# A change to a kernel

A Trainium2 kernel in raw Bass. Each change is traced through the code before it is run; then its result is given, and at the end why.

## The inputs

From the reference program:

~~~python
D_MODEL = 2048
BATCH = 1
SEQ = 256
DEPTH = 1
MIX_WIDTH = D_MODEL
MLA_WIDTH = D_MODEL // 2
HGRN_WIDTH = MIX_WIDTH - MLA_WIDTH
MLA_HEADS = 8
MLA_V_DIM = MLA_WIDTH // MLA_HEADS
MLA_NOPE_DIM = 128
MLA_ROPE_DIM = 64
MLA_Q_RANK = D_MODEL // 4
MLA_KV_RANK = D_MODEL // 8
ROPE_BASE = 10000.0
Q_BLOCK = 128
HGRN_HEADS = 8
HGRN_KEY_DIM = 128
HGRN_VAL_DIM = HGRN_WIDTH // HGRN_HEADS
HGRN_QK_WIDTH = HGRN_HEADS * HGRN_KEY_DIM
HGRN_CHUNK = 64
D_FF = 4 * D_MODEL
NORM_EPS = 1e-6
N_MOD = 6
IN_WIDTH = MLA_Q_RANK + MLA_KV_RANK + MLA_ROPE_DIM + 3 * HGRN_QK_WIDTH + 2 * HGRN_WIDTH
GRID_W = 64
WIN_R = 8
WIN_C = 16
ATTN_HEADS = 8
HEAD_DIM = 128
D_ATTN = ATTN_HEADS * HEAD_DIM
D_CONV = D_MODEL // 2
CONV_WIDTH = 31
CONV_PAD = CONV_WIDTH // 2
D_FF_2 = -(-8 * D_MODEL // (3 * 256)) * 256
EPS = 1e-6
IN_SPLITS = [D_ATTN, D_ATTN, D_ATTN, D_CONV, D_CONV, D_MODEL, D_MODEL]
N_IN = sum(IN_SPLITS)
_drawn_inputs = setup_inputs
def setup_inputs(seed=0):
    out = dict(first_inputs(seed))
    for name, value in second_inputs(seed + 1).items():
        if name != "x":
            out[name + "_2"] = value
    return out
def setup_inputs(seed=0):
    import zlib
    import numpy as np
    out = dict(_drawn_inputs(seed))
    spreads = {}
    factors = {'post_mix_g': 2.77,
     'pre_mlp_g': 2.831,
     'post_mlp_g': 2.819,
     'q_norm_g': 8.0,
     'kv_norm_g': 5.683,
     'hgrn_norm_g': 12.739,
     'hgrn_lb_logits_fwd': 3.093,
     'hgrn_lb_logits_bwd': 3.414,
     'rpb_2': 2.677,
     'conv_ln_b_2': 3.74,
     'b_dw_2': 2.782}
    for name, (base, spread) in spreads.items():
        noise = np.random.default_rng([zlib.crc32(name.encode()), seed]).standard_normal(out[name].shape)
        drawn = base * np.exp(spread * noise) if base else spread * noise
        out[name] = __import__('jax').numpy.asarray(drawn.astype(out[name].dtype))
    for name, factor in factors.items():
        out[name] = (out[name] * factor).astype(out[name].dtype)
    return out
~~~

## The kernel

This version passes the check below. Parts that the changes do not touch are left out, as marked.

~~~python
from contextlib import ExitStack
import numpy as np
import concourse.bass as bass
from concourse import mybir
F32 = mybir.dt.float32
F32R = mybir.dt.float32r
I32 = mybir.dt.int32
U8 = mybir.dt.uint8
ALU = mybir.AluOpType
ACT = mybir.ActivationFunctionType
AX = mybir.AxisListType
P = 128
T = 256
D = 2048
DT = D // P
HEADS = 8
KT = 4
CW = 256
NK = 2
NW = 512
SLOTS = 4
MW = 1024
# ... lines 23 to 28 left out
EPS = 1e-6
# ... lines 30 to 40 left out
ROUND_TAPS = 10, 4, 17
# ... lines 42 to 59 left out
    half = ROPE // 2
# ... lines 61 to 84 left out
    def __init__(self, w, act, row_tile=0, row_tiles=DT, col0=0, width=CW, tiles=(0, P), out=None,
                 kind="plain", step=CW, tmp=None):
        self.w, self.act, self.row_tile, self.row_tiles = w, act, row_tile, row_tiles
        self.col0, self.width, self.tiles, self.out, self.kind = col0, width, tiles, out, kind
        self.step, self.tmp = step, tmp
        self.by_token = kind.startswith("tokens")
        depth = NK if self.by_token else KT
        self.chunks = [(k, min(depth, row_tiles - k)) for k in range(0, row_tiles, depth)]
class Phase:
    def __init__(self, name, iters, body, side=(), outer=False):
        self.name, self.iters, self.body, self.side = name, iters, body, list(side)
        self.chunks = [(b, k0, kn) for b, (lin, _, _) in enumerate(body) for k0, kn in lin.chunks]
        if outer:
            self.chunks.sort(key=lambda c: c[1])
        self.n_chunks = len(self.chunks)
        self.n_panels = len(body)
        self.slot_uses = [sum(j % SLOTS == s for j in range(self.n_chunks)) for s in range(SLOTS)]
# ... lines 102 to 105 left out
    for ph in phases:
        ph.piece0 = pieces
        assert ph.iters == 1 or len(ph.side) % MOD_SLOTS == 0
        pieces += len(ph.side) * ph.iters
def plan(phases, uses):
    chunks, uses, panels, extras, halves = 0, list(uses), 0, 0, 0
    last = [None] * SLOTS
    for ph in phases:
        ph.chunk0, ph.use0, ph.panel0, ph.extra0, ph.half0 = chunks, list(uses), panels, extras, halves
        ph.last_before = list(last)
        for s in range(SLOTS):
            uses[s] += ph.slot_uses[s] * ph.iters
        ph.n_extra = sum(EXTRA[lin.kind] for lin, _, _ in ph.body)
# ... lines 119 to 126 left out
def build(nc, d, out):
    ctx = ExitStack()
    with ctx:
        at = [-(-nc.sbuf_base // 32) * 32]
        SBUF_END = nc.sbuf_usable_end
        def place(name, shape, dt, offset=None):
            size = int(np.prod(shape[1:])) * {F32: 4, F32R: 4, I32: 4, U8: 1}[dt]
            size = -(-size // 32) * 32
            if offset is None:
                offset = at[0]
                at[0] += size
            assert offset + size <= SBUF_END, (name, offset, size)
            return nc.alloc_sbuf_tensor_at(name, shape, dt, offset=offset)
# ... lines 140 to 147 left out
        x_tok = place("x_tok", [P, 2, D], F32)
# ... lines 149 to 160 left out
        lb = place("lb", [P, 4, HEADS], F32)
        ring = place("ring", [P, 4, T], F32)
        rstd = place("rstd", [P, T], F32)
# ... lines 164 to 176 stand in the diff
        ident = consts[:, C_IDENT:C_IDENT + P]
        v_rows = place("v_rows", [P, V_TILES, P], F32, big + 2 * D * 4)
        masks_i = place("masks_i", [P, 2 * len(LEVELS) * P // 2], I32, big + (2 * D + V_TILES * P) * 4)
        xh_0 = place("xh_0", [P, 2, D], F32, big + 24 * size_tile)
        x_turned = place("x_turned", [P, DT, T], F32, big + 48 * size_tile)
        mod_acc_2 = place("mod_acc_2", [P, 2, MW], F32, big + 48 * size_tile)
        mod_acc = place("mod_acc", [P, 2, MW], F32, big + 64 * size_tile)
        mod_w = place("mod_w", [P, MOD_SLOTS, MW], F32, big + 72 * size_tile)
        scale_row = mod_acc[0:1, 1, 0:NW]
# ... lines 186 to 235 left out
        y_4 = place("y_4", [P, 2, D], F32, acts_at)
        row_4 = place("row_4", [P, D], F32, big + 2 * (D_FF2 // P) * size_tile)
# ... lines 238 to 253 left out
        w_or = lin(d["w_out"][0], acts[:, HEADS:], row_tile=HEADS, row_tiles=HEADS, width=NW, step=NW,
                   kind="tokens_add")
# ... lines 256 to 265 left out
        out_2 = lin(d["w_out_2"][0], acts, width=NW, step=NW, kind="tokens")
# ... lines 267 to 295 left out
        by_name = {ph.name: ph for ph in phases}
# ... lines 297 to 301 left out
        summed = sem("summed")
# ... lines 303 to 306 left out
        side_products = sem("side_products")
        mod_mm = sem("mod_mm")
        mods_done = sem("mods_done")
# ... lines 310 to 313 left out
        def freed(ph, it, j, first):
            if j >= SLOTS:
                return chunk_seq(ph, it, j - SLOTS) + 1
            if first:
# ... lines 318 to 323 stand in the diff
            return ph.piece0 + it * len(ph.side) + n
        def pieces_at(ph, j):
            return [(n, *piece) for n, (at_chunk, *piece) in enumerate(ph.side) if at_chunk == j]
        def side_all(name):
            ph = by_name[name]
            return ph.piece0 + len(ph.side) * ph.iters
# ... lines 330 to 342 left out
        def summed_all(name):
            ph = by_name[name]
            return ph.panel0 + ph.n_panels * ph.iters
# ... lines 346 to 352 left out
        class Count:
            def __init__(self, sem_, base=0):
                self.sem, self.base = sem_, base
# ... lines 356 to 360 left out
        def count(name, steps):
            if name not in shared:
                shared[name] = [sem(name), 0]
            c = Count(*shared[name])
            shared[name][1] += steps
            return c
        class Split:
            def __init__(self, src, tiles, dst):
                self.src, self.tiles, self.dst = src, tiles, dst
                self.hi = count("split_hi", tiles // 2)
                self.lo = count("split_lo", tiles // 2)
        class Attention:
            def __init__(self, v, v_tok, prob, prob_t, dst, scale, bias=None, lag=1):
                self.dst = dst
                self.lag = lag
                self.v, self.v_tok, self.prob, self.prob_t = v, v_tok, prob, prob_t
                self.scale, self.bias = scale, bias
                self.v_turned = count("att_v_turned", UNITS)
                self.v_moved = count("att_v_moved", 4)
                self.scores = count("att_scores", UNITS)
                self.biased = count("att_biased", UNITS if bias is not None else 0)
                self.maxed = count("att_maxed", 2 * UNITS)
                self.exped = count("att_exped", UNITS)
                self.inverted = count("att_inverted", UNITS)
                self.normed = count("att_normed", UNITS)
                self.turned = count("att_turned", UNITS)
                self.moved = count("att_moved", UNITS)
                self.out = count("att_out", HEADS)
# ... lines 389 to 396 stand in the diff
                self.first_half = count("first_half", 1)
                self.half_added = count("y_half_added", 1 if partial else 0)
                self.squared = count("y_squared", 8)
# ... lines 400 to 409 stand in the diff
                self.ring = count("h_ring", DT if shift else 0)
                self.hi = count("h_high", DT)
                self.lo = count("h_low", DT)
        row_3_landed, row_4_landed = sem("row_3_landed"), sem("row_4_landed")
        t_1 = Turn(xh_0, gains, (mods, 0), x_turned, 1)
        att1 = Attention(kv1[:, :, 1, :], v1_tok, prob1, prob1_t, att_out, MLA_SCALE, lag=2)
        o_1 = Tokens(y_1, row_1, gate_col, True)
        t_2 = Turn(xh_1, gains, (mods, 3 * DT))
        o_2 = Tokens(y_2, row_2, gate_col, True)
        t_3 = Turn(y_2, column("mix_pre_g_2", 0, DT))
        att2 = Attention(None, v2_tok, prob2, prob2_t, heads_2, NA_SCALE, bias, lag=2)
        s_conv = Split(zc, HEADS, acts[:, HEADS:2 * HEADS])
# ... lines 422 to 430 stand in the diff
            sem, ("const_set", "cols_turned", "cols_moved", "x_parked"))
        x_loads = sem("x_loads")
# ... lines 433 to 455 left out
        def _(sp):
            sp.dma_start(consts[:, :], d["consts"]).then_inc(loads, 16)
            for dst, src in vector_loads(d, v_rows, early=True):
                sp.dma_start(dst, src).then_inc(loads, 16)
# ... lines 460 to 474 left out
            def chunk(ph, it, j, first):
# ... lines 476 to 480 left out
                row = (lin_.row_tile + k0) * P
                panel = p0 + it * stride
                src = lin_.w[row:row + kn * P, bass.ds(panel * lin_.step + lin_.col0, lin_.width)]
                slot = j % SLOTS
                to = wide[0][:, slot, 0:kn, 0:lin_.width] if lin_.by_token else w_raw[:, slot, 0:kn, 0:lin_.width]
# ... lines 486 to 518 left out
            for g in range(8):
                half, quarter = divmod(g, 4)
                cut = slice(quarter * NW, (quarter + 1) * NW)
# ... lines 522 to 525 left out
        def _(pool):
            pool.dma_start(masks_i[:, :], d["masks"]).then_inc(late_loads, 16)
            for dst, src in vector_loads(d, v_rows, early=False):
                pool.dma_start(dst, src).then_inc(late_loads, 16)
            pool.dma_start(pos_i[ROPE:P, :],
                           d["positions"][0:1, :].to_broadcast([ROPE, T])).then_inc(pos_landed, 16)
            pool.wait_ge(summed, summed_all("down_1"))
            pool.wait_ge(*t_3.turned(DT))
            for r in range(GRID_ROWS):
                for i in range(GRID_ROWS):
                    src = bass.AP(d["rpb_2"].tensor,
# ... lines 537 to 540 left out
                    pool.wait_ge(chunk_used, chunk_seq(by_name["in_c"], pair // 4, 2 * (pair % 4)) + 1)
                    pool.dma_start(bias[rows, r // 2, :, i, :], src).then_inc(bias_landed, 16)
            pool.wait_ge(ln_norm, 2 * HEADS)
            pool.dma_start(row_3[:, :], d["mix_post_g_2"][0:1, :].to_broadcast([P, D])).then_inc(row_3_landed, 16)
            pool.wait_ge(extra, extra_all("gate_up"))
            pool.dma_start(row_4[:, :], d["ffn_post_g_2"][0:1, :].to_broadcast([P, D])).then_inc(row_4_landed, 16)
        @block.tensor
        def _(pe):
            def panel(ph, it, b, first):
                lin_ = ph.body[b][0]
                seq, pair = panel_seq(ph, it, b), bank_pair(ph, b)
                if not (first and ph.panel0 + b < 2):
                    pe.wait_ge(summed, seq - 1)
                ids = chunk_ids(ph, b)
                for j in ids:
# ... lines 556 to 565 stand in the diff
                            lo = w_lo[:, slot, k, c:c + P]
                            bank = 2 * pair + n
                            pe.matmul(ps[:, bank, :], hi, lin_.act[:, kk, :, :], start=at_first,
                                      stop=False, skip_group_check=True)
                            mm = pe.matmul(ps[:, bank, 0:T], lo, lin_.act[:, kk, 0, :], start=False,
# ... lines 571 to 573 left out
            def token_chunk(ph, j, halves=(0, 1)):
# ... lines 575 to 577 left out
                if halves[0] == 0:
# ... lines 579 to 676 left out
            def beside(ph, j, first):
# ... lines 678 to 680 left out
                if ph.name == "in_f":
                    if j < 5:
                        rotate(j)
                    if j == 9:
                        pe.wait_ge(rot_done, 15)
                        pe.wait_ge(summed, summed_all("ukv"))
# ... lines 687 to 691 left out
                    if j in (31, 32):
                        pe.wait_ge(*att1.lo(HEADS))
                        pe.wait_ge(side_products, ph.piece0 + 17)
                        sum_mods(mod_acc_2, [j - 31], 5)
                    if j == 47:
                        pe.wait_ge(side_products, side_all("in_f"))
                        sum_mods(mod_acc, [0, 1])
                if ph.name in ("in_hg", "w_oa"):
                    hgrn_step(j if ph.name == "in_hg" else by_name["in_hg"].n_chunks + j)
                if ph.name == "w_or" and j == 3:
# ... lines 702 to 711 stand in the diff
                if ph.name == "down_0" and j == 10:
                    pe.wait_ge(gate_ready, 2)
                    spread_row(o_2)
                if ph.name == "in_v2" and j % 2 == 1 and j < 13:
                    bias_step((j + 3) // 2)
                if ph.name == "in_g" and j == 8:
                    pe.wait_ge(summed, summed_all("in_v2"))
                if ph.name == "in_g" and j % 3 == 2 and (j + 1) // 3 < ATT_STEPS:
                    attention_step(att2, scores_2, (j + 1) // 3)
                if ph.name in turns and first and j < 2:
                    turn(turns[ph.name], range(4 * j + 8, 4 * j + 12))
# ... lines 723 to 732 left out
            def sum_mods(acc, groups, bank=4):
                for g in groups:
                    for i in range(8):
                        mm = pe.matmul(ps[:, bank, 8 * g + i:8 * g + i + 1], acc[:, g, i * P:(i + 1) * P],
                                       ones[:, 0:1], start=True, stop=True)
                    mm.then_inc(mod_mm, 1)
# ... lines 739 to 863 left out
            def level_step(step):
# ... lines 865 to 868 left out
                kk, qq = ((kf, hq), (kb, qb))[way]
# ... lines 870 to 876 left out
            def off_diagonal():
                pe.wait_ge(level_selected, N_STEPS)
                pe.wait_ge(level_updated, 3 * N_STEPS)
                for way in range(2):
                    kk, qq = ((kf, hq), (kb, qb))[way]
                    for h in range(HEADS):
                        s, t = (0, P) if way == 0 else (P, 0)
                        pe.matmul(ps[:, 4 + 2 * way + h // 4, (h % 4) * P:(h % 4 + 1) * P],
                                  kk[:, h, s:s + P], qq[:, h, t:t + P], start=True, stop=True).then_inc(off_mm, 1)
# ... lines 886 to 901 left out
            def spread_heads():
                pe.wait_ge(*ho_stat(3))
                pe.wait_ge(ho_moved, 4)
                for h in range(HEADS):
                    mm = pe.matmul(ps[:, 4 + h // 2, (h % 2) * T:(h % 2 + 1) * T],
                                   consts[0:HEADS, C_IDENT + h:C_IDENT + h + 1].to_broadcast([HEADS, P]),
                                   rstd_h, start=True, stop=True)
# ... lines 909 to 917 stand in the diff
            def before_in_v2():
                pe.wait_ge(bias_landed, 16 * GRID_ROWS ** 2)
# ... lines 920 to 951 left out
        def _(act):
# ... lines 953 to 987 left out
            def token_squares(ph, b):
# ... lines 989 to 991 left out
                if kind in ("tokens_raw", "tokens_part"):
                    cut = slice(p0 * lin_.step, p0 * lin_.step + lin_.width)
                    o = lin_.out[:, :, cut] if kind == "tokens_raw" else by_tokens[ph.name].y[:, :, cut]
                    if seq:
                        act.wait_ge(summed, seq)
                    act.copy(o, ps[:, bank:bank + 2, 0:lin_.width]).then_inc(summed, 1)
                    if ph.name == "in_s" and b < 2:
                        act.wait_ge(summed, seq + 1)
# ... lines 1000 to 1004 left out
                if kind == "tokens_add":
                    act.wait_ge(summed, panel_seq(ph, 0, b) + 1)
                for half in range(2):
                    if b or half:
                        act.wait_ge(*o.squared(2 * b + half))
                    if kind == "tokens":
                        if half == 1:
                            act.wait_ge(*o.weighed(b + 1))
# ... lines 1013 to 1020 stand in the diff
                    if b or half:
                        act.wait_ge(lat_squared, 2 * b + half)
                    act.activation(square[:, 0:rank], tok[:, half, 0:rank], ACT.Square,
                                   accum_out=lat_root[:, b, half:half + 1]).then_inc(lat_squared, 1)
# ... lines 1025 to 1027 left out
            def latent_scale():
                act.wait_ge(lat_stat, 4)
                for b, (tok, rank) in enumerate(((q_tok, Q_RANK), (kv_tok, KV_RANK))):
                    for half in range(2):
                        act.activation(tok[:, half, 0:rank], tok[:, half, 0:rank], ACT.Identity,
                                       scale=lat_root[:, b, half:half + 1]).then_inc(lat_scaled, 1)
            def latent_high():
                act.wait_ge(lat_turned, 1)
                for k in LATENT_ORDER:
                    src = ps[:, k % 4, k // 4 * T:(k // 4 + 1) * T]
                    if k == 6:
                        act.copy(kr[ROPE:P, :], src[ROPE:P]).then_inc(kr_moved, 1)
                    else:
                        act.activation(lat[:, k, 0, :], src, ACT.Identity, scale=latent_gain(k)).then_inc(lat_hi, 1)
            def keep_row(o):
                for i in range(4):
                    act.wait_ge(*o.row_mm(1))
                    act.copy(o.row[:, i * NW:(i + 1) * NW], ps[:, 4 + i, :]).then_inc(o.row_moved.sem, 1)
            def pieces():
                for i in range(8):
                    quarter, half = divmod(i, 2)
                    yield i, half, slice(quarter * NW, (quarter + 1) * NW)
            def turn_norm(t):
                for i, half, cut in pieces():
                    if i:
                        act.wait_ge(*t.squared(i))
                    act.activation(square, x_tok[:, half, cut], ACT.Square,
                                   accum_out=x_sums[:, half, i // 2:i // 2 + 1]).then_inc(t.squared.sem, 1)
                root(x_root[:, :], t.stat)
                act.wait_ge(*t.stat(3))
                for i, half, cut in sorted(pieces(), key=lambda p: p[1]):
                    act.activation(t.xh[:, half, cut], x_tok[:, half, cut], ACT.Identity,
                                   scale=x_root[:, half:half + 1]).then_inc(t.scaled.sem, 1)
# ... lines 1061 to 1066 stand in the diff
                    else:
                        act.wait_ge(*o.half_added(1))
                    src = o.y[:, half, b * NW:(b + 1) * NW]
                else:
                    if half:
                        act.wait_ge(chunk_used, chunk_seq(ph, 0, ph.n_chunks - 1) + 1)
                    else:
                        act.wait_ge(*o.first_half(1))
# ... lines 1075 to 1090 stand in the diff
            def turn_high(t, tiles):
                for k in tiles:
                    if t.shift is not None:
                        act.wait_ge(*t.ring(k + 1))
                        act.copy(acts[:, k, 0, :], ring[:, k % 4, :]).then_inc(t.hi.sem, 1)
                    else:
                        act.wait_ge(*t.turned((k | 1) + 1))
                        act.activation(acts[:, k, 0, :], ps[:, 4 + k // 2 % 4, k % 2 * T:(k % 2 + 1) * T], ACT.Identity,
                                       scale=t.gain[:, k:k + 1]).then_inc(t.hi.sem, 1)
            def root(ap, stat, half=0):
                act.wait_ge(*stat(3 * half + 1))
                act.activation(ap, ap, ACT.Sqrt).then_inc(stat.sem, 1)
            def split_tiles(s, first, end):
                for k in range(first, end, 2):
                    act.copy(s.dst[:, k:k + 2, 0, :], s.src[:, k:k + 2, :]).then_inc(s.hi.sem, 1)
# ... lines 1106 to 1110 left out
            def attention_step(a, u):
                if u < UNITS:
# ... lines 1113 to 1115 left out
                    src = ps[:, 4 + u % 2, 0:T] if a.bias is None else a.prob[:, u % 2, :]
                    act.activation(a.prob[:, u % 2, :], src, ACT.Exp, bias=small[:, u, 1:2],
                                   scale=a.scale if a.bias is None else 1.0,
                                   accum_out=small[:, u, 2:3]).then_inc(a.exped.sem, 1)
# ... lines 1120 to 1231 left out
            def hgrn_step(g):
# ... lines 1233 to 1237 left out
                if g == 22:
# ... lines 1239 to 1242 left out
                    act.wait_ge(summed, summed_all("in_hg"))
                    act.activation(hb[:, :, :], hg[:, :, :], ACT.Sigmoid).then_inc(hg_sig, 1)
                if g == 24:
                    flat = qb[:].rearrange("p h t -> p (h t)")
                    squared = kf[:].rearrange("p h t -> p (h t)")
                    for i in range(4):
                        cut = slice(i * 512, (i + 1) * 512)
                        act.wait_ge(ho_mm, 2 * i + 2)
                        act.copy(flat[:, cut], ps[:, 4 + i, :]).then_inc(ho_moved, 1)
                        act.wait_ge(ho_moved, i + 1)
                        act.activation(squared[:, cut], flat[:, cut], ACT.Square).then_inc(ho_sq, 1)
                if g == 26:
                    root(rstd_h, ho_stat)
                if g == 29:
                    for i in range(2):
                        heads = slice(4 * i, 4 * i + 4)
                        act.wait_ge(h_out, 2 * i + 2)
                        act.copy(acts[:, HEADS + 4 * i:HEADS + 4 * i + 4, 0, :], qb[:, heads, :]).then_inc(h_hi, 1)
# ... lines 1261 to 1285 stand in the diff
                for half in range(2):
                    square_last(o, ph, half)
                    root(y_root[:, half:half + 1], o.stat, half)
            def gate_z():
                act.wait_ge(summed, summed_all("in_c"))
                act.activation(cb[:, 0:4, :], cb[:, 0:4, :], ACT.Sigmoid).then_inc(cb_sig, 1)
            def before_att_o():
                act.wait_ge(summed, summed_all("in_g"))
# ... lines 1294 to 1298 left out
            boundaries = {"up_0": (o_1, t_2), "in_c": (o_2, t_3), "gate_up": (o_3, t_4)}
# ... lines 1300 to 1307 left out
        def _(dve):
            count = [0]
            def link(ins):
                ins.then_inc(dve_chain, 1)
                count[0] += 1
                dve.wait_ge(dve_chain, count[0])
            def remainder(ph, it, j):
# ... lines 1315 to 1317 left out
                cut = (slice(None), slot, slice(0, kn), slice(0, lin_.width))
                raw, high, low = wide if lin_.by_token else (w_raw, w_hi, w_lo)
                dve.tensor_tensor(low[cut], raw[cut], high[cut].bitcast(F32), ALU.subtract).then_inc(lo_ready, 1)
# ... lines 1321 to 1325 left out
            def beside(ph, it, j, first):
# ... lines 1327 to 1331 left out
                if ph.name == "in_f":
# ... lines 1333 to 1336 left out
                    if j == 36:
                        take_mods(2, 4, 5)
                        gate_gain("post_mix_g", 2)
# ... lines 1340 to 1348 stand in the diff
                if ph.name in ("in_hg", "w_oa"):
                    hgrn_step(j if ph.name == "in_hg" else by_name["in_hg"].n_chunks + j)
                if ph.name == "in_v2" and j % 2 == 1:
# ... lines 1352 to 1360 left out
                if ph.name in ("in_qk", "in_v2", "in_g"):
                    round_ = ("in_qk", "in_v2", "in_g").index(ph.name)
                    taps, before = ROUND_TAPS[round_], sum(ROUND_TAPS[:round_])
# ... lines 1364 to 1368 left out
            def modulation(ph, it, first, n, section, r, i):
# ... lines 1370 to 1376 left out
                else:
                    dve.wait_ge(side_products, piece_seq(ph, it, n) - 1)
                    ins = dve.scalar_tensor_tensor(acc, mod_w[:, slot, :], c, acc, ALU.mult, ALU.add)
                ins.then_inc(side_products, 1)
            def convolution(tile, n, done):
                tap = (PAD, *range(PAD), *range(PAD + 1, TAPS))[n]
                shift = tap - PAD
                to, end = max(0, -shift), min(T, T - shift)
# ... lines 1385 to 1390 left out
                else:
                    dve.wait_ge(conv_step, done)
                    ins = dve.scalar_tensor_tensor(o, z_, w, o, ALU.mult, ALU.add)
                ins.then_inc(conv_step, 1)
            def evict(ph, it, b, first):
# ... lines 1396 to 1418 left out
                elif lin_.kind == "gated_add":
# ... lines 1420 to 1422 left out
                    dve.tensor_tensor(o, o, tmp, ALU.add).then_inc(extra, 1)
# ... lines 1424 to 1437 left out
            def token_evict(ph, b):
# ... lines 1439 to 1444 left out
                cut, bank = slice(b * NW, (b + 1) * NW), 2 * bank_pair(ph, b)
                dve.wait_ge(chunk_used, chunk_seq(ph, 0, chunk_ids(ph, b)[-1]) + 1)
                if kind == "tokens_add":
                    dve.tensor_tensor(o.y[:, :, cut], o.y[:, :, cut], ps[:, bank:bank + 2, :],
# ... lines 1449 to 1454 stand in the diff
                    dve.tensor_tensor(o.y[:, 1, cut], ps[:, bank + 1, :], o.row[:, cut],
                                      ALU.mult).then_inc(o.weighed.sem, 1)
# ... lines 1457 to 1462 stand in the diff
                    dve.wait_ge(*o.row_ready)
                dve.wait_ge(*o.squared(2 * b + 2))
# ... lines 1465 to 1474 stand in the diff
                dve.tensor_scalar(ap[:, half:half + 1], ap[:, half:half + 1], 1.0 / D, EPS, ALU.mult,
                                  ALU.add).then_inc(stat.sem, 1)
            def half_inverse(ap, stat, half):
                dve.wait_ge(*stat(3 * half + 2))
                dve.reciprocal(ap[:, half:half + 1], ap[:, half:half + 1]).then_inc(stat.sem, 1)
                dve.wait_ge(*stat(3 * half + 3))
            def add_last(o, ph, half):
                b = ph.n_panels - 1
                if o.partial:
# ... lines 1484 to 1487 left out
                    y = o.y[:, half, b * NW:(b + 1) * NW]
                    ins = dve.tensor_tensor(y, y, ps[:, 2 * bank_pair(ph, b) + half, :], ALU.add)
                    ins.then_inc(*((summed, 1) if half else (o.half_added.sem, 1)))
            def weigh_last(o, ph, half):
                b = ph.n_panels - 1
# ... lines 1493 to 1518 stand in the diff
                        tile, c0 = t.shift
                        if k >= 4:
                            dve.wait_ge(*t.lo(k - 3))
                        dve.wait_ge(*t.turned((k | 1) + 1))
                        src = ps[:, 4 + k // 2 % 4, k % 2 * T:(k % 2 + 1) * T]
                        dve.tensor_scalar(ring[:, k % 4, :], src, t.gain[:, k:k + 1],
                                          tile[:, c0 + k:c0 + k + 1], ALU.mult, ALU.add).then_inc(t.ring.sem, 1)
                    if k >= 2:
                        n = k - 2
                        dve.wait_ge(*t.hi(n + 1 if t.shift else (n | 1) + 1))
                        hi = acts[:, n, 0, :].bitcast(F32)
                        if t.shift is not None:
                            ins = dve.tensor_tensor(acts[:, n, 1, :], ring[:, n % 4, :], hi, ALU.subtract)
                        else:
                            src = ps[:, 4 + n // 2 % 4, n % 2 * T:(n % 2 + 1) * T]
                            ins = dve.scalar_tensor_tensor(acts[:, n, 1, :], src,
                                                           t.gain[:, n:n + 1], hi, ALU.mult, ALU.subtract)
                        ins.then_inc(t.lo.sem, 1)
                dve.wait_ge(*t.lo(DT))
# ... lines 1538 to 1571 stand in the diff
                    dve.wait_ge(*o.squared(7 + half))
                    half_root(y_sums, y_root, o.stat, half)
                    weigh_last(o, ph, half)
                    half_inverse(y_root, o.stat, half)
                    residual(o, ph, o.y, half)
            def invert_root(ap, stat):
                dve.wait_ge(*stat(2))
                dve.reciprocal(ap, ap).then_inc(stat.sem, 1)
                dve.wait_ge(*stat(3))
            def latent_norm():
                dve.wait_ge(lat_squared, 4)
                for b, rank in enumerate((Q_RANK, KV_RANK)):
                    dve.tensor_scalar(lat_root[:, b, :], lat_root[:, b, :], 1.0 / rank, EPS, ALU.mult,
                                      ALU.add).then_inc(lat_stat, 1)
# ... lines 1586 to 1594 left out
            def scale_gain(name, scale):
                link(dve.scalar_tensor_tensor(gains[:, :], mods[:, scale * DT:(scale + 1) * DT], 1.0,
                                              column(name, 0, DT), ALU.add, ALU.mult))
# ... lines 1598 to 1605 left out
            def attention_step(a, u):
                if u < UNITS:
                    dve.wait_ge(*a.scores(u + 1))
                    src = ps[:, 4 + u % 2, 0:T]
                    if a.bias is not None:
# ... lines 1611 to 1618 left out
                        src = a.prob[:, u % 2, :]
# ... lines 1620 to 1671 left out
            def take_mods(groups, before, bank=4):
                dve.wait_ge(mod_mm, before + groups)
                at_ = 8 * before
                dve.tensor_tensor(mods[:, at_:at_ + 8 * groups], ps[:, bank, 0:8 * groups],
                                  column("b_mod", at_, 8 * groups), ALU.add).then_inc(mods_done, groups)
                dve.wait_ge(mods_done, before + groups)
# ... lines 1678 to 1700 left out
            def shift_piece(block, p):
# ... lines 1702 to 1707 left out
                for k in range(2):
# ... lines 1709 to 1711 left out
                    else:
                        dve.wait_ge(shift_used, 2 * n + k)
                        ins = dve.scalar_tensor_tensor(acc, w, c, acc, ALU.mult, ALU.add)
# ... lines 1715 to 1912 left out
    before = None
    for ph, after in zip(phases, [*phases[1:], None]):
        last = len(ph.body) - 1
# ... lines 1916 to 1919 left out
        before = (ph, ph.iters - 1, last, ph.iters == 1)
# ... lines 1921 to 1924 left out
        src = d[name].rearrange("a (r p) -> (a r) p", p=P) if name != "w_dw_2" else \
# ... lines 1926 to 1954 left out
~~~

## The check

Each version is built for the chip and then run in the instruction-level simulator with its race detector on. The run must end, and the outputs must be finite and agree with the reference within bounds. A version can fail by a data race, a semaphore race, a deadlock, NaN or inf, wrong values, a read of memory that it has not written, or a refusal by the build. The simulator fills memory that was never written with NaN and refuses most reads of bytes that still belong to an earlier tile. The race detector takes semaphore waits and drains, with what follows from them, as order. Queue order serves between TensorE's matmuls and transposes, except in the row-tile case below; on another engine it does not order a compute instruction's write after an earlier compute instruction's read, whatever the distance. It also counts as data races, when nothing orders them, two engines on one PSUM bank and 32-partition quadrant, reads included; two matmuls from different row tiles of one tiling mode into one bank and quadrant; and two Pool instructions in which different Q7 cores both read or both write the same 16 partitions, the cores being counted from each operand's start partition. A wait on an engine's compute instruction covers its earlier compute instructions. Most reads of SBUF or PSUM bytes last written under another tensor's name are refused, padding included.

## Change 1, to the kernel above

~~~diff
--- before.py
+++ after.py
@@ -164,13 +164,15 @@
         rstd_h = rstd[0:HEADS, :]
         small = place("small", [P, 16, 4], F32)
         spare = place("spare", [P, 2], F32)
-        y_last = ring[:, 2:4, :].rearrange("p k t -> p (k t)")
         square = ring[:, 0:2, :].rearrange("p k t -> p (k t)")
         gate_col = place("gate_col", [P, DT], F32)
         lat_root = place("lat_root", [P, 2, 2], F32)
         y_sums = place("y_sums", [P, 2, D // NW], F32)
         x_sums = place("x_sums", [P, 2, D // NW], F32)
         y_root = place("y_root", [P, 2], F32)
+        mean_x = place("mean_x", [P, 2], F32)
+        parts = place("parts", [P, 2, 2, D // NW], F32)
+        whole = place("whole", [P, 2, 2], F32)
         x_root = place("x_root", [P, 2], F32)
         size_tile = T * 4
         ps = ctx.enter_context(nc.psum_tensor("ps", [P, 8, 512], F32))
@@ -318,6 +320,7 @@
                 before = ph.last_before[j % SLOTS]
                 return None if before is None else before + 1
             return chunk_seq(ph, it - 1, max(i for i in range(ph.n_chunks) if i % SLOTS == j % SLOTS)) + 1
+        IDLE_BANK = 2 * ((by_name["w_or"].panel0 + 2) % 2)
         def panel_seq(ph, it, b):
             return ph.panel0 + it * ph.n_panels + b
         def piece_seq(ph, it, n):
@@ -389,8 +392,8 @@
                 self.hi = count("att_hi", HEADS)
                 self.lo = count("att_lo", HEADS)
         class Tokens:
-            def __init__(self, y, row, gain=None, partial=False, row_landed=None):
-                self.y, self.row, self.gain, self.partial = y, row, gain, partial
+            def __init__(self, y, row, gain=None, partial=False, row_landed=None, stream=True):
+                self.y, self.row, self.gain, self.partial, self.stream = y, row, gain, partial, stream
                 self.row_mm = count("row_mm", 1 if row_landed is None else 0)
                 self.row_moved = count("row_moved", 4 if row_landed is None else 0)
                 self.row_ready = self.row_moved(4) if row_landed is None else (row_landed, 16)
@@ -400,10 +403,12 @@
                 self.weighed = count("y_weighed", 5 if partial else 4)
                 self.stat = count("y_stat", 6)
                 self.added = count("x_added", 8)
+                self.crossed = count("y_crossed", 8 if stream else 0)
+                self.power = count("w_squared", 8 if stream else 0)
         class Turn:
             def __init__(self, xh, gain, shift=None, parked=None, halves=2):
                 self.xh, self.gain, self.shift, self.parked = xh, gain, shift, parked
-                self.squared = count("x_squared", 8)
+                self.squared = count("x_squared", 8 if halves == 1 else 0)
                 self.stat = count("x_stat", 3 * halves)
                 self.scaled = count("xh_scaled", 8)
                 self.turned = count("xh_turned", DT)
@@ -422,9 +427,19 @@
         s_merged = Split(gate2, DT, acts)
         o_3 = Tokens(y_3, row_3, row_landed=row_3_landed)
         t_4 = Turn(y_3, column("ffn_pre_g_2", 0, DT))
-        o_4 = Tokens(y_4, row_4, row_landed=row_4_landed)
+        o_4 = Tokens(y_4, row_4, row_landed=row_4_landed, stream=False)
         last_of = {"w_or": o_1, "down_1": o_2, "out_2": o_3, "down_2": o_4}
         by_tokens = {"w_oa": o_1, "w_or": o_1, "down_0": o_2, "down_1": o_2, "out_2": o_3, "down_2": o_4}
+        ADDED = (0, 0), (0, 1), (1, 0), (1, 1), (0, 2), (1, 2), (0, 3), (1, 3)
+        def y_last(o, half):
+            return o.row[:, half * NW:(half + 1) * NW]
+        def weighed_at(o, b, half):
+            ph = by_name["out_2"]
+            if b < D // NW - 1:
+                return (summed, panel_seq(ph, 0, b) + 1) if half == 0 else o.weighed(b + 1)
+            return o.weighed(4) if half == 0 else (summed, summed_all("out_2"))
+        def added_at(o, half, quarter):
+            return o.added(ADDED.index((half, quarter)) + 1 if o.stream else 4 * half + quarter + 1)
         dve_chain = sem("dve_chain")
         loads = sem("loads")
         const_set, cols_turned, cols_moved, x_parked = map(
@@ -556,10 +571,12 @@
                     _, k0, kn = ph.chunks[j]
                     slot = j % SLOTS
                     pe.wait_ge(lo_ready, chunk_seq(ph, it, j) + 1)
-                    if first and b == 0 and ph.name in ready:
+                    if first and b == 0 and ph.name in ready and ph.name not in turns:
                         pe.wait_ge(*ready[ph.name](k0 + kn))
                     for k in range(kn):
                         kk = k0 + k
+                        if first and b == 0 and ph.name in turns:
+                            pe.wait_ge(*ready[ph.name](kk + 1))
                         at_first, at_last = j == ids[0] and k == 0, j == ids[-1] and k == kn - 1
                         for n, c in enumerate(lin_.tiles):
                             hi = w_hi[:, slot, k, c:c + P]
@@ -702,10 +719,6 @@
                     pe.wait_ge(gate_ready, 1)
                     pe.wait_ge(h_out, 2)
                     spread_row(o_1)
-                if ph.name == "w_or" and j in (10, 11):
-                    pe.wait_ge(side_products, side_all("w_or"))
-                    pe.wait_ge(*o_1.row_moved(4))
-                    sum_mods(mod_acc, [j - 10])
                 if ph.name == "down_0" and j in (1, 2):
                     pe.wait_ge(side_products, side_all("up_0"))
                     sum_mods(mod_acc, [j - 1])
@@ -909,9 +922,12 @@
                     if h % 4 == 3:
                         mm.then_inc(ho_sum, 1)
             def before_up_0():
-                pe.wait_ge(mods_done, 10)
+                pe.wait_ge(side_products, side_all("w_or"))
+                pe.wait_ge(summed, summed_all("w_or") - 1)
+                sum_mods(mod_acc, [0, 1], IDLE_BANK)
                 turn_first(t_2)
                 turn(t_2, range(8))
+                pe.wait_ge(mods_done, 10)
             def before_in_c():
                 turn_first(t_3)
                 turn(t_3, range(8))
@@ -1013,8 +1029,30 @@
                         src = ps[:, 2 * bank_pair(ph, b) + half, :]
                     else:
                         src = o.y[:, half, b * NW:(b + 1) * NW]
+                    if o.stream and b >= 2 and half == 0 and o.partial:
+                        act.wait_ge(*o.power(2 * (b - 1)))
+                    if o.stream and b >= 1 and not o.partial:
+                        act.wait_ge(*o.power(2 * (b - 1) + half))
                     act.activation(square, src, ACT.Square,
                                    accum_out=y_sums[:, half, b:b + 1]).then_inc(o.squared.sem, 1)
+                    if o.stream and b and not o.partial:
+                        weighed_square(o, b - 1, half)
+                if o.stream and b and o.partial:
+                    weighed_square(o, b - 1, 0)
+                    weighed_square(o, b - 1, 1)
+            def weighed_square(o, b, half, after=None):
+                last = b == D // NW - 1
+                act.wait_ge(*o.squared(after if after is not None else 2 * b + 4 if o.partial else 2 * b + 3 + half))
+                if 2 * b + half:
+                    act.wait_ge(*o.power(2 * b + half))
+                if o.partial:
+                    act.wait_ge(*o.weighed(4 + half if last else b + 1))
+                    src = y_last(o, half) if last else o.y[:, half, b * NW:(b + 1) * NW]
+                else:
+                    act.wait_ge(*weighed_at(o, b, half))
+                    src = o.y[:, half, b * NW:(b + 1) * NW]
+                act.activation(square, src, ACT.Square, scale=D ** -0.5,
+                               accum_out=parts[:, half, 1, b:b + 1]).then_inc(o.power.sem, 1)
             def latent_squares(b):
                 tok, rank = ((q_tok, Q_RANK), (kv_tok, KV_RANK))[b]
                 for half in range(2):
@@ -1061,6 +1099,8 @@
             def square_last(o, ph, half):
                 b = ph.n_panels - 1
                 act.wait_ge(*o.squared(2 * b + half))
+                if o.stream:
+                    act.wait_ge(*o.power(7 if half else 5))
                 if o.partial:
                     if half:
                         act.wait_ge(summed, panel_seq(ph, 0, b) + 1)
@@ -1075,16 +1115,9 @@
                     src = ps[:, 2 * bank_pair(ph, b) + half, :]
                 act.activation(square, src, ACT.Square,
                                accum_out=y_sums[:, half, b:b + 1]).then_inc(o.squared.sem, 1)
-            def square_stream(o, t, half):
-                for quarter in range(4):
-                    n = 4 * half + quarter
-                    act.wait_ge(*o.added(n + 1))
-                    if quarter:
-                        act.wait_ge(*t.squared(n))
-                    act.activation(square, x_tok[:, half, quarter * NW:(quarter + 1) * NW], ACT.Square,
-                                   accum_out=x_sums[:, half, quarter:quarter + 1]).then_inc(t.squared.sem, 1)
-            def scale_half(t, half, quarter):
+            def scale_half(o, t, half, quarter):
                 act.wait_ge(*t.stat(3 * half + 3))
+                act.wait_ge(*added_at(o, half, quarter))
                 cut = slice(quarter * NW, (quarter + 1) * NW)
                 act.activation(t.xh[:, half, cut], x_tok[:, half, cut], ACT.Identity,
                                scale=x_root[:, half:half + 1]).then_inc(t.scaled.sem, 1)
@@ -1261,25 +1294,26 @@
             def load_root():
                 act.activation(spare[:, 1:2], spare[:, 0:1], ACT.Sqrt)
             def boundary(o, t, before, ph):
+                weighed_square(o, 2, 0, 6)
                 square_last(o, before, 0)
                 root(y_root[:, 0:1], o.stat, 0)
+                weighed_square(o, 2, 1, 7)
+                weighed_square(o, 3, 0, 7)
+                root(x_root[:, 0:1], t.stat, 0)
+                scale_half(o, t, 0, 0)
+                scale_half(o, t, 0, 1)
+                square_last(o, before, 1)
+                weighed_square(o, 3, 1, 8)
+                root(y_root[:, 1:2], o.stat, 1)
                 round_chunk(ph, 0, 0, True)
-                square_stream(o, t, 0)
-                act.wait_ge(*t.squared(4))
-                square_last(o, before, 1)
-                root(x_root[:, 0:1], t.stat, 0)
-                root(y_root[:, 1:2], o.stat, 1)
-                scale_half(t, 0, 0)
-                scale_half(t, 0, 1)
-                square_stream(o, t, 1)
                 root(x_root[:, 1:2], t.stat, 1)
-                scale_half(t, 1, 0)
-                scale_half(t, 1, 1)
+                scale_half(o, t, 1, 0)
+                scale_half(o, t, 1, 1)
                 turn_high(t, range(4))
                 for quarter in range(1, 4):
                     if quarter > 1:
-                        scale_half(t, 0, quarter)
-                        scale_half(t, 1, quarter)
+                        scale_half(o, t, 0, quarter)
+                        scale_half(o, t, 1, quarter)
                     round_chunk(ph, 0, quarter, True)
                     turn_high(t, range(4 * quarter, 4 * quarter + 4))
             def finish(o, ph):
@@ -1340,9 +1374,6 @@
                     forget_step(j)
                 if ph.name == "in_hg" and j == 0:
                     take_mods(2, 6)
-                if ph.name == "w_or" and j == 15:
-                    take_mods(2, 8)
-                    scale_gain("pre_mlp_g", 4)
                 if ph.name == "down_0" and j == 7:
                     take_mods(2, 10)
                     gate_gain("post_mlp_g", 5)
@@ -1449,6 +1480,8 @@
                                       ALU.add).then_inc(summed, 1)
                     if b:
                         weigh(o, b - 1)
+                        cross(o, b - 1, 0)
+                        cross(o, b - 1, 1)
                 else:
                     if b == 0:
                         dve.wait_ge(*o.row_ready)
@@ -1457,6 +1490,9 @@
                     dve.wait_ge(*o.squared(2 * b + 1))
                     dve.tensor_tensor(o.y[:, 0, cut], ps[:, bank, :], o.row[:, cut],
                                       ALU.mult).then_inc(summed, 1)
+                    if o.stream:
+                        cross(o, b, 0)
+                        cross(o, b, 1)
             def weigh(o, b):
                 cut = slice(b * NW, (b + 1) * NW)
                 if b == 0:
@@ -1465,10 +1501,36 @@
                 dve.tensor_tensor(o.y[:, :, cut], o.y[:, :, cut],
                                   o.row[:, cut].rearrange("p (o n) -> p o n", o=1).to_broadcast([P, 2, NW]),
                                   ALU.mult).then_inc(o.weighed.sem, 1)
+            def cross(o, b, half):
+                last = b == D // NW - 1
+                if o is o_1 and b == 0 and half == 0:
+                    dve.wait_ge(x_loads, 64)
+                if 2 * b + half:
+                    dve.wait_ge(*o.crossed(2 * b + half))
+                if o.partial:
+                    dve.wait_ge(*o.weighed(4 + half if last else b + 1))
+                    w = y_last(o, half) if last else o.y[:, half, b * NW:(b + 1) * NW]
+                else:
+                    dve.wait_ge(*weighed_at(o, b, half))
+                    w = o.y[:, half, b * NW:(b + 1) * NW]
+                dve.scalar_tensor_tensor(o.row[:, min(b, 2) * NW:(min(b, 2) + 1) * NW], w, 2.0 / D, x_tok[:, half, b * NW:(b + 1) * NW], ALU.mult,
+                                         ALU.mult, accum_out=parts[:, half, 0, b:b + 1]).then_inc(o.crossed.sem, 1)
+            def stream_root(o, t, half):
+                r = y_root[:, half:half + 1]
+                dve.wait_ge(*o.crossed(7 + half))
+                dve.wait_ge(*o.power(7 + half))
+                link(dve.tensor_reduce(whole[:, half, :], parts[:, half, :, :], AX.X, ALU.add))
+                link(dve.tensor_scalar(whole[:, half, 1:2], whole[:, half, 1:2], r, whole[:, half, 0:1],
+                                       ALU.mult, ALU.add))
+                link(dve.tensor_scalar(mean_x[:, half:half + 1], whole[:, half, 1:2], r, mean_x[:, half:half + 1],
+                                       ALU.mult, ALU.add))
+                dve.tensor_scalar(x_root[:, half:half + 1], mean_x[:, half:half + 1], 0.0, EPS, ALU.max,
+                                  ALU.add).then_inc(t.stat.sem, 1)
             def inverse_root(sums, ap, stat, squared):
                 dve.wait_ge(*squared(8))
-                link(dve.tensor_reduce(ap, sums[:, :, :], AX.X, ALU.add))
-                dve.tensor_scalar(ap, ap, 1.0 / D, EPS, ALU.mult, ALU.add).then_inc(stat.sem, 1)
+                link(dve.tensor_reduce(mean_x[:, :], sums[:, :, :], AX.X, ALU.add))
+                link(dve.tensor_scalar(mean_x[:, :], mean_x[:, :], 1.0 / D, None, ALU.mult))
+                dve.tensor_scalar(ap, mean_x[:, :], EPS, None, ALU.add).then_inc(stat.sem, 1)
                 invert_root(ap, stat)
             def half_root(sums, ap, stat, half):
                 link(dve.tensor_reduce(ap[:, half:half + 1], sums[:, half, :], AX.X, ALU.add))
@@ -1493,26 +1555,28 @@
                 y, row = o.y[:, half, b * NW:(b + 1) * NW], o.row[:, b * NW:(b + 1) * NW]
                 if o.partial:
                     if half:
-                        dve.wait_ge(*o.added(4))
                         dve.wait_ge(summed, panel_seq(ph, 0, b) + 1)
                     else:
                         dve.wait_ge(*o.half_added(1))
-                    dve.tensor_tensor(y_last, y, row, ALU.mult).then_inc(o.weighed.sem, 1)
+                    dve.tensor_tensor(y_last(o, half), y, row, ALU.mult).then_inc(o.weighed.sem, 1)
                 else:
                     ins = dve.tensor_tensor(y, ps[:, 2 * bank_pair(ph, b) + half, :], row, ALU.mult)
                     ins.then_inc(*((summed, 1) if half else (o.weighed.sem, 1)))
-            def residual(o, ph, to, half):
+            def residual(o, ph, to, half, quarters=range(4)):
                 if o.partial or not half:
                     dve.wait_ge(*o.weighed(4 + half))
                 else:
                     dve.wait_ge(summed, summed_all(ph.name))
-                for quarter in range(4):
+                for quarter in quarters:
                     cut = slice(quarter * NW, (quarter + 1) * NW)
-                    y = y_last if o.partial and quarter == 3 else o.y[:, half, cut]
+                    y = y_last(o, half) if o.partial and quarter == 3 else o.y[:, half, cut]
                     dve.scalar_tensor_tensor(to[:, half, cut], y, y_root[:, half:half + 1],
                                              x_tok[:, half, cut], ALU.mult, ALU.add).then_inc(o.added.sem, 1)
-            def turn_low(t, ph):
+            def turn_low(o, t, before, ph):
                 for k in range(DT + 2):
+                    if k in (2, 6):
+                        residual(o, before, x_tok, 0, [2 + k // 4])
+                        residual(o, before, x_tok, 1, [2 + k // 4])
                     if k in (6, 10, 14):
                         remainder(ph, 0, k // 4)
                     if t.shift is not None and k < DT:
@@ -1538,34 +1602,39 @@
             def boundary(o, t, before, ph):
                 if o.partial:
                     weigh(o, 2)
+                    cross(o, 2, 0)
                 add_last(o, before, 0)
                 if o.partial:
                     weigh_last(o, before, 0)
+                    cross(o, 2, 1)
                 dve.wait_ge(*o.squared(7))
                 half_root(y_sums, y_root, o.stat, 0)
                 if not o.partial:
                     weigh_last(o, before, 0)
+                cross(o, 3, 0)
                 half_inverse(y_root, o.stat, 0)
-                if ph.name == "up_0":
-                    dve.wait_ge(x_loads, 64)
-                residual(o, before, x_tok, 0)
+                residual(o, before, x_tok, 0, [0])
+                stream_root(o, t, 0)
+                residual(o, before, x_tok, 0, [1])
+                half_inverse(x_root, t.stat, 0)
                 add_last(o, before, 1)
                 if o.partial:
                     weigh_last(o, before, 1)
-                dve.wait_ge(*t.squared(4))
-                half_root(x_sums, x_root, t.stat, 0)
                 dve.wait_ge(*o.squared(8))
                 half_root(y_sums, y_root, o.stat, 1)
-                half_inverse(x_root, t.stat, 0)
                 if not o.partial:
                     weigh_last(o, before, 1)
+                cross(o, 3, 1)
                 half_inverse(y_root, o.stat, 1)
-                residual(o, before, x_tok, 1)
+                stream_root(o, t, 1)
+                residual(o, before, x_tok, 1, [0])
+                half_inverse(x_root, t.stat, 1)
+                residual(o, before, x_tok, 1, [1])
+                if ph.name == "up_0":
+                    take_mods(2, 8, IDLE_BANK)
+                    scale_gain("pre_mlp_g", 4)
                 remainder(ph, 0, 0)
-                dve.wait_ge(*t.squared(8))
-                half_root(x_sums, x_root, t.stat, 1)
-                half_inverse(x_root, t.stat, 1)
-                turn_low(t, ph)
+                turn_low(o, t, before, ph)
             def finish(o, ph):
                 for half in range(2):
                     add_last(o, ph, half)
~~~

### Trace

1. Inventory, in diff order.
- `y_last` leaves `ring[:, 2:4]`. `mean_x`, `parts` and `whole` are added (32 + 64 + 32 bytes per partition).
- `IDLE_BANK` names the pair of w_or panel 2.
- `Tokens` gains `stream`, `crossed` and `power`; `x_squared` counts only for one-half turns. `y_last(o, half)` now lies in `o.row`. `ADDED`, `weighed_at` and `added_at` are new.
- PE waits `ready` per tile in turn phases. `sum_mods` for groups 8 and 9 moves to `before_up_0`, in IDLE_BANK.
- ACT adds `weighed_square`, drops `square_stream` and reorders `boundary`.
- DVE moves `take_mods(2, 8)`, adds `cross` and `stream_root`, and splits `residual`.

2. Is the algebra right? x' = x + r·w, so mean x'² = mean x² + r·(2/D)Σwx + r²·Σw²/D. `cross` accumulates w·(2/D)·x into `parts[..., 0, b]`. `weighed_square` uses `scale=D ** -0.5`, giving w²/D in `parts[..., 1, b]`. `whole` is [P, 2] per half from [P, 2, 4] reduced over X. The two scalar ops then form `w1*r + w0` and `that*r + mean_x`, in fp32 SBUF with fp32 pointer scalars. Each is in `link`, as the Trainium skill's Vector engine page demands for a same-engine read after write. `mean_x` is first written by `inverse_root` as sum/D for t_1. Its caller is left out.

3. ACT's partial sequence (o_1, o_2), with `square` rewritten each time.
- Panel 0: squared 1, 2.
- Panel 1: squared 3, 4; `weighed_square(0,0)` waits squared(4), weighed(1) → power 1; (0,1) waits power(1) → 2.
- Panel 2: half 0 waits power(2); squared 5, 6; powers 3, 4.
- Boundary: (2,0,6) waits squared(6), power(4), weighed(3) → 5. `square_last(0)` waits power(5) → squared 7. (2,1,7) → 6. (3,0,7) waits weighed(4) → 7. `square_last(1)` waits power(7) → squared 8. (3,1,8) waits weighed(5) → 8.
Every rewrite of `square` is preceded by a wait on the previous writer.

4. The non-partial sequence (o_3). b=1, half 0: power(0), squared 3, then (0,0) waits squared(3) and summed of panel 0 → power 1. Half 1 waits power(1), squared 4, then (0,1) waits weighed(1) → 2. b=2 gives powers 3 and 4. The boundary waits weighed(3), weighed(4) and finally `summed_all("out_2")`. All are produced by DVE instructions ahead of any DVE wait on these powers.

5. Does `cross` destroy row data still needed? It writes row block min(b, 2). Blocks 0 and 1 are overwritten after weigh(0) and weigh(1), through weighed(b+1). For o_3, cross(b,0) waits summed, issued after the half-1 product that also read the block; a wait on an engine's compute instruction covers its earlier compute instructions. Block 3 is never overwritten, so `weigh_last` reads a sound row for both halves. `y_last(o,0)` takes block 0 after cross(2,0) waited crossed(4); `y_last(o,1)` takes block 1, whose last write is also covered by crossed(4). cross(3,0) rewrites block 2 after crossed(6).

6. Are writes to `x_tok` ordered after the reads by cross? residual 0[0] and 0[1] come after cross(3,0), which waited crossed(6). Quarter 3 of half 0 comes after `stream_root` waited crossed(7), and half 1 after crossed(8). For o_1 `x_loads` 64 is now awaited before cross(0,0); the point at which SP issues that reload is left out.

7. Boundary deadlock walk.
- DVE: weigh 2, cross(2,0), add_last 0, weigh_last 0, cross(2,1), squared(7), y half_root, cross(3,0), half_inverse (stat 2), residual 0[0], `stream_root` waits power(7).
- ACT reaches power 7 with only weighed(4) and the y root in front, then waits t.stat(1), given by `stream_root`. scale_half(0,0) and (0,1) need t.stat(3) and added 1, 2, issued before `half_inverse(x_root, ...)` completes.
- DVE's add_last 1 and weigh_last 1 precede squared(8), which ACT supplies after its scales. power(8) needs weighed(5), or the final summed for o_3; both precede stream_root 1. No cycle appears.

8. Residual order against `ADDED`: 0[0], 0[1], 1[0], 1[1], then k=2 gives 0[2], 1[2] and k=6 gives 0[3], 1[3]. Values 1 to 8 match the tuple. ACT's quarter 2 scales need added(5), (6), available before DVE tile 2; PE's turn of tiles 8 to 11 follows chunk 0, needing lo(4), made at k=5. DVE needs those turned tiles only at k=8. Quarter 3 needs k=6 and is wanted at k=12, after PE chunk 1 with lo(8) from k=9.

9. `scale_half` writes y_2 or y_3, the same bytes as `o.y`. Readers include cross and residual (DVE, covered by added_at) and weighed_square (ACT, where queue order does not order the write). t.stat(3) follows DVE's wait on power(7), and t.stat(6) on power(8), so the ACT reads are closed transitively. For t_2 the target is xh_1, now written before the last half of w_or ends; its placement is left out, as are row_1 and row_2, which now live until k=6. Pool's later loads wait `t_3.turned(DT)`, downstream of added(8).

10. IDLE_BANK. w_or has 4 panels, panel 3 is on the other pair. PE waits summed_all − 1, so panel 2 is read out; panel 3's read-out by DVE uses different banks, and ACT's squares for o_1 read `y`. The Trainium skill's PSUM page makes different banks safe. up_0's panel 0 returns to this same pair. Is take_mods finished? `pe.wait_ge(mods_done, 10)` now ends before_up_0, and the read increments 8 to 10. DVE reaches it after residual 1[1], while PE's turn of 8 tiles needs only scaled 4: no cycle. `scale_gain` is linked before turn_low, and mod_acc's next writer follows the wait on mod_mm 10.

11. The per-tile PE wait asks lo(kk+1), one per tile; hi precedes lo. `square` (ring 0:2) is overwritten by turn_low only after power(8). o_4 has `stream=False`, and finish keeps added order 4·half + quarter.

12. Weighing: no printed line shows a fault. The riskiest access is up_0's first matmul into IDLE_BANK, closed by `pe.wait_ge(mods_done, 10)`; next is the in-place `scale_half` over y, closed by t.stat after power. The residual risk is in the left-out placement of xh_1 and row_2 and the time of the x reload. The forecast is a pass.

Verdict before the run: it passes the check (chance of passing: 77 in 100).

### Result

The version passed the check. It also gave the right result on a Trainium2 chip.

## Why change 1 passed

A near version deadlocked:

~~~text
DeadlockException: Deadlock detected!
simulate(): machine quiescent with 43 timeline(s) still parked — deadlock:
  core 0 I-10663: parked on SemWait { wait: SyncWait { sync_type: semaphore, id: 130, ant_name: Some("xh_scaled"), wait_mode: sem_ge_imm, wait_value: Some(25), wait_reg: None }, receive_overhead_ns: 29 }
  core 0 I-148
~~~

From that version to this one:

~~~diff
--- before.py
+++ after.py
@@ -1101,5 +1101,5 @@
                 act.wait_ge(*o.squared(2 * b + half))
                 if o.stream:
-                    act.wait_ge(*o.power(7 if half else 5 if o.partial else 4))
+                    act.wait_ge(*o.power(7 if half else 5))
                 if o.partial:
                     if half:
@@ -1295,6 +1295,5 @@
                 act.activation(spare[:, 1:2], spare[:, 0:1], ACT.Sqrt)
             def boundary(o, t, before, ph):
-                if o.partial:
-                    weighed_square(o, 2, 0, 6)
+                weighed_square(o, 2, 0, 6)
                 square_last(o, before, 0)
                 root(y_root[:, 0:1], o.stat, 0)
~~~

The easiest break is the shared `w_squared` chain at the non-partial boundary (`o_3`, `t_4`). In `token_squares`, o_3 squares its weighed panel b-1 at b=1 and b=2, so `power` stands at 4 on entry. `weighed_square(o, 2, 0, 6)`, now called for both kinds, raises it to 5. `square_last` waits `o.power(7 if half else 5)`, `weighed_square(o, 2, 1, 7)` waits power(5) and gives 6, and (3,0) gives 7. DVE's `stream_root` waits for that 7.

The near version issued (2,0) only `if o.partial`. For o_3, `square_last` passed at 4, but (2,1) then waited for power(5), which only ACT's own missing instruction could give. ACT stopped before `scale_half`. The message fits: `xh_scaled` grows by 8 per Turn, so t_1 to t_3 make 24, and a wait for 25 is t_4's first scaled piece. That this waiter is PE's first turn of t_4 is likely; the message names no engine.

The other edge is the final half. (3,1) needs `summed_all("out_2")`, given by `weigh_last(o, before, 1)` after `stream_root(o, t, 0)` but before `stream_root(o, t, 1)`. The rule comes from the code: each count waited for needs an issued increment that does not sit behind the waiter.

The trace in hindsight. Step 7, with the counts of steps 3 and 4, decided the forecast.
- Step 4 is false in "All are produced by DVE instructions ahead of any DVE wait on these powers": the final summed comes from `weigh_last(o, before, 1)`, after `stream_root(o, t, 0)` has waited for power(7). That wait needs only weighed(4).
- Step 4 also stopped o_3's count at 4 and never named the (2,0) call that gives 5, the place where the near version failed.
- Step 7 is false for o_3 in "add_last 1 and weigh_last 1 precede squared(8)": under `if not o.partial`, weigh_last 1 follows the wait for squared(8).

Steps 6 and 9 rested on left-out placements or the reload of x, step 11 on the left-out `ready`. The pass settles these doubts for the checked run.

To carry over. When a helper that both increments and waits on a shared count is called under a flag, count the semaphore separately for each kind of object, through the boundary, and find the instruction that issues each value waited for.
